# A change to a kernel

A Trainium2 kernel in raw Bass for eight cores. Each change is traced through the code before it is run; then its result is given, and at the end why.

## The inputs

From the reference program:

~~~python
D_MODEL = 1024
BATCH = 8
SEQ = 2048
DEPTH = 2
CHUNK = 64
N_MIXERS = 2
N_A = (DEPTH + 1) // 2
N_B = DEPTH // 2
GMLP_BLOCK = 128
D_GATE = 2 * D_MODEL
A_GROUPS = 8
A_GROUP_DIM = D_GATE // A_GROUPS
CONV_WIDTH = 3
D_FF = 4 * D_MODEL
LN_EPS = 1e-5
DEEPNORM_ALPHA = (2.0 * DEPTH) ** 0.25
DEEPNORM_BETA = (8.0 * DEPTH) ** -0.25
kernel_name = "hybrid_sgu_shortconv_deepnorm_trunk"
def setup_inputs(seed: int = 0) -> dict:
    key = jax.random.key(seed)
    ks = jax.random.split(key, 20)
    f32 = jnp.float32
    nrm = lambda k, shape, scale: jax.random.normal(k, shape, f32) * scale
    x = jax.random.normal(ks[0], (BATCH, SEQ, D_MODEL), f32)
    ln_g = 1.0 + nrm(ks[1], (DEPTH, 2, D_MODEL), 0.02)
    ln_b = nrm(ks[2], (DEPTH, 2, D_MODEL), 0.02)
    a_w_in = nrm(ks[3], (N_A, D_MODEL, 2 * D_GATE), D_MODEL ** -0.5)
    a_b_in = nrm(ks[4], (N_A, 2 * D_GATE), 0.02)
    a_v_g = 1.0 + nrm(ks[5], (N_A, D_GATE), 0.02)
    a_v_b = nrm(ks[6], (N_A, D_GATE), 0.02)
    a_w_s = nrm(ks[7], (N_A, A_GROUPS, GMLP_BLOCK, GMLP_BLOCK), GMLP_BLOCK ** -0.5)
    a_b_s = 1.0 + nrm(ks[8], (N_A, A_GROUPS, GMLP_BLOCK), 0.02)
    a_w_out = nrm(ks[9], (N_A, D_GATE, D_MODEL), DEEPNORM_BETA * D_GATE ** -0.5)
    a_b_out = nrm(ks[10], (N_A, D_MODEL), 0.02)
    b_w_in = nrm(ks[11], (N_B, D_MODEL, 3 * D_MODEL), D_MODEL ** -0.5)
    b_conv = nrm(ks[12], (N_B, CONV_WIDTH, D_MODEL), CONV_WIDTH ** -0.5)
    b_w_out = nrm(ks[13], (N_B, D_MODEL, D_MODEL), DEEPNORM_BETA * D_MODEL ** -0.5)
    mlp_w1 = nrm(ks[14], (DEPTH, D_MODEL, D_FF), D_MODEL ** -0.5)
    mlp_w2 = nrm(ks[15], (DEPTH, D_FF, D_MODEL), DEEPNORM_BETA * D_FF ** -0.5)
    return {"x": x, "ln_g": ln_g, "ln_b": ln_b,
            "a_w_in": a_w_in, "a_b_in": a_b_in, "a_v_g": a_v_g, "a_v_b": a_v_b,
            "a_w_s": a_w_s, "a_b_s": a_b_s, "a_w_out": a_w_out, "a_b_out": a_b_out,
            "b_w_in": b_w_in, "b_conv": b_conv, "b_w_out": b_w_out,
            "mlp_w1": mlp_w1, "mlp_w2": mlp_w2}
~~~

## The kernel

This version passes the check below. Parts that the changes do not touch are left out, as marked.

~~~python
from contextlib import ExitStack
import itertools
import numpy as np
import concourse.bass as bass
import concourse.mybir as mybir
from concourse.bass_utils import run_bass_kernel_spmd
F32 = mybir.dt.float32
BF16 = mybir.dt.bfloat16
AF = mybir.ActivationFunctionType
ALU = mybir.AluOpType
D = 1024
SEQ = 2048
NB = 8
TH = 1024
NT = TH // 128
ALPHA = float((2.0 * 2) ** 0.25)
# ... lines 17 to 21 left out
def _tblock(w, r0, nr, c0):
    nk = nr // 128
    return w[r0:r0 + nr, c0:c0 + 512].reshape(nk, 128, 512).transpose(1, 0, 2).reshape(128, nk * 512)
def prepare_weights(inp):
# ... lines 26 to 47 left out
    cols = np.zeros((128, 73), np.float32)
    cols[0::32, 72] = 1.0
    b_in = f(inp["a_b_in"])[0]
    cols[:, 0:16] = b_in[:2048].reshape(16, 128).T
    cols[:, 16:32] = f(inp["a_v_g"])[0].reshape(16, 128).T
    cols[:, 32:48] = f(inp["a_v_b"])[0].reshape(16, 128).T
    conv = f(inp["b_conv"])[0]
    for k in range(3):
        cols[:, 48 + k * 8:48 + (k + 1) * 8] = conv[k].reshape(8, 128).T
# ... lines 57 to 66 left out
    return {"wsm": wsm, "wbig": wbig, "cols": cols, "rows": rows, "wsT": wsT}
SM_BASE = {"a_u": 0, "b_in": 16, "w1_0": 24, "w1_1": 56}
BIG_BASE = {"a_v": 0, "a_out": 2, "w2_0": 4, "w2_1": 8, "b_out": 12, "b_in_c": 13, "b_in_h": 14}
NCOLS = 73
NSM = 7
G0 = 7
SM_SEQ = []
# ... lines 74 to 84 left out
SM_AT = {k[:3]: n for n, k in enumerate(SM_SEQ)}
BIG_AT = {k[:3]: n for n, k in enumerate(BIG_SEQ)}
class Tally:
# ... lines 88 to 91 left out
    def done(self, sem, *steps, by=1):
        v = self.count.get(sem, 0) + by
        self.count[sem] = v
        for k in steps:
            self.value[sem, k] = v
        return by
    def at(self, sem, step):
        return 16 if self.known is None else self.known[sem, step]
def f_jobs(n):
    groups = [list(range(G0))] + [list(range(a, min(a + 2, n))) for a in range(G0, n, 2)]
    return [(gi == 0, tb, k, i) for gi, grp in enumerate(groups) for tb in range(2) for k, i in enumerate(grp)]
def build_nc(known=None):
# ... lines 104 to 107 left out
    cols_d = nc.dram_tensor("cols", [128, NCOLS], F32, kind="ExternalInput")
# ... lines 109 to 119 left out
    done, at = tally.done, tally.at
    es = ExitStack()
    with es:
        def sb(name, shape, dt):
            return es.enter_context(nc.sbuf_tensor(name, shape, dt))
        xres = sb("xres", [128, NT, D], F32)
        xT = sb("xT", [128, 8, TH], BF16)
        H = sb("H", [128, 16, TH], BF16)
# ... lines 128 to 137 left out
        ones_bf = sb("ones_bf", [128, 128], BF16)
        ident = sb("ident", [128, 128], BF16)
        cols = sb("cols_sb", [128, NCOLS], F32)
# ... lines 141 to 145 left out
        part = [sb(f"part{i}", [128, 4], F32) for i in range(2)]
# ... lines 147 to 150 left out
        psum = [es.enter_context(nc.psum_tensor(f"ps{i}", [128, 512], F32)) for i in range(8)]
# ... lines 152 to 154 left out
        def S(name):
            if name not in sems:
                sems[name] = es.enter_context(nc.semaphore("s_" + name))
            return sems[name]
        bank_of = {}
# ... lines 160 to 162 left out
        ALL, VB, GB = tuple(range(8)), tuple(range(6)), (6, 7)
# ... lines 164 to 171 left out
        def xb_free(e, h, s, tt):
# ... lines 173 to 180 left out
            else:
                e.wait_ge(S("full"), at("full", ("T",) + old + (1,)))
# ... lines 183 to 198 left out
        def _(e):
            def bank(job, sem, step, ring=ALL):
                n = bank_n.get(ring, 0)
                bank_n[ring] = n + 1
                b = ring[n % len(ring)]
                if bank_emptied[b] is not None:
                    e.wait_ge(S(bank_emptied[b][0]), at(*bank_emptied[b]))
                bank_emptied[b] = (sem, step)
                bank_of[job] = b
                return psum[b]
            def transpose(h, s, tt, ring=ALL):
                xs = xb_slot(h, s, tt)
                if s == 0:
                    e.wait_ge(S("xb_cast"), at("xb_cast", tt))
                else:
                    e.wait_ge(S("xb_act"), at("xb_act", (h, s, tt)))
                for q in range(2):
                    ps = bank(("T", h, s, tt, q), "xT", (h, s, tt, q), ring)
                    for c in range(4):
                        ins = e.matmul(ps[:, c * 128:(c + 1) * 128],
                                       xb[xs][:, (4 * q + c) * 128:(4 * q + c + 1) * 128],
                                       ident[:], start=True, stop=True)
                    ins.then_inc(S("full"), done("full", ("T", h, s, tt, q)))
            def gemm_f(ps, w, tb, *steps):
# ... lines 223 to 228 stand in the diff
                    e.wait_ge(S("ws%d" % slot), at("ws%d" % slot, n))
                return [wsm[slot][:, kc, :] for kc in range(8)]
            def quarter_ready(key, q):
                n = BIG_AT[key]
                e.wait_ge(S("wb%d_%d" % (n % 4, q)), at("wb%d_%d" % (n % 4, q), n))
            def x_ready(h, s, tb):
                if (h, s) == (1, 0):
                    e.wait_ge(S("trx%d" % tb), at("trx%d" % tb, 3))
                    return
                mine = range(4 * tb, 4 * tb + 4)
                by_pe = [tt for tt in mine if not by_dma(h, s, tt)]
                if by_pe:
                    e.wait_ge(S("xT"), at("xT", (h, s, by_pe[-1], 1)))
                for tt in mine:
                    if by_dma(h, s, tt):
                        sem, step = moved_by_dma(h, s, tt)
                        e.wait_ge(S(sem), at(sem, step))
            def gate(h, p, g):
                if g == 0:
                    e.wait_ge(S("vn"), at("vn", (h, 2 * p + 1)))
                ps = bank(("g", h, p, g), "gate", (h, p, 2 * g + 1), GB)
                for j in range(2):
                    c = 2 * g + j
                    for i in range(2):
                        ins = e.matmul(ps[:, (2 * j + i) * 128:(2 * j + i + 1) * 128],
                                       vn(2 * p + i)[:, c * 128:(c + 1) * 128], wsT[:, g, :], start=True, stop=True)
                ins.then_inc(S("full"), done("full", ("g", h, p, g)))
            def open_with_bias(banks, rows):
                for i, ps in enumerate(banks):
# ... lines 258 to 275 stand in the diff
                    if (tt, cb) not in v_bank:
                        for c in range(4):
                            v_bank[tt, c] = bank(("v", h, tt, c), "v", (h, tt, c), VB if (h or tt > 1) else ALL)
                        open_with_bias([v_bank[tt, c] for c in range(4)], bhl[0])
                    key = ("av", h, cb // 2)
                    slot, e0 = BIG_AT[key] % 4, (cb % 2) * 8
                    ps = v_bank[tt, cb]
                    for kc in range(8):
                        if tt == 0 and kc % 4 == 0:
                            quarter_ready(key, (e0 + kc) // 4)
                        ins = e.matmul(ps[:], xT[:, kc, tt * 128:(tt + 1) * 128], wbig[slot][:, e0 + kc, :],
                                       start=False, stop=(kc == 7))
                    ins.then_inc(S("full"), done("full", ("v", h, tt, cb), ("big", BIG_AT[key], tt, cb % 2)))
                    if h == 0 and (tt, cb) == (2, 0):
                        e.wait_ge(S("wsT_clean"), at("wsT_clean", 0))
                        for j in range(2):
                            ps = bank(("b2", j), "bias2", j, GB)
                            for g in range(4):
                                ins = e.matmul(ps[:, g * 128:(g + 1) * 128], ones_bf[:], wsT[:, 4 * j + g, :],
                                               start=True, stop=True)
                            ins.then_inc(S("full"), done("full", ("b2", j)))
                    for p, g in gates_v(tt, cb):
                        gate(h, p, g)
                o_bank = {}
                for tt in range(NT):
                    if tt % 2 == 0:
                        for t, cb in itertools.product((tt, tt + 1), range(2)):
                            o_bank[t, cb] = bank(("ao", h, t, cb), "acc", ("ao", h, t, cb), VB)
                        open_with_bias([o_bank[t, cb] for t in (tt, tt + 1) for cb in range(2)], bhl[1])
                    for cb in range(2):
                        key = ("ao", h, cb)
                        slot = BIG_AT[key] % 4
                        ps = o_bank[tt, cb]
                        for kc in range(16):
                            if tt == 0 and kc % 4 == 0:
                                quarter_ready(key, kc // 4)
                            if cb == 0 and tt % 2 == 0 and kc % 4 == 0:
                                e.wait_ge(S("gated"), at("gated", (h, tt // 2, kc // 2 + 1)))
                            ins = e.matmul(ps[:], H[:, kc, tt * 128:(tt + 1) * 128], wbig[slot][:, kc, :],
                                           start=False, stop=(kc == 15))
                        ins.then_inc(S("full"), done("full", ("ao", h, tt, cb), ("big", BIG_AT[key], tt)))
                        for p, g in gates_o(tt, cb):
                            gate(h, p, g)
            def expand(h, l, g, tb):
                nm1 = "w1b" if l else "w1"
                sn = SM_AT[nm1, h, g]
                w = small(sn, tb == 0)
                ps = bank((nm1, h, g, tb), "relu", (nm1, h, g, tb))
                gemm_f(ps, w, tb, (nm1, h, g, tb), ("sm", sn, tb))
            def last_tile(nm2):
                for q, (c0, n) in enumerate(LAST):
                    slot, o = BIG_AT[nm2, 1, 2 + c0 // 512] % 4, c0 % 512
                    ps = bank((nm2, 1, 1, 7, q), "acc", (nm2, 1, 1, 7, q))
                    for kc in range(16):
                        ins = e.matmul(ps[:, 0:n], H[:, kc, 896:1024], wbig[slot][:, kc, o:o + n],
                                       start=(kc == 0), stop=(kc == 15))
                    ins.then_inc(S("full"), done("full", (nm2, 1, 1, 7, q)))
            def mlp(h, l):
                s = 1 if l == 0 else 3
                nm1, nm2 = ("w1", "w2") if l == 0 else ("w1b", "w2b")
                for fh in range(2):
                    for first, tb, k, i in f_jobs(16):
                        if l == 1 and fh == 0 and first and tb == 0:
                            continue
                        if first and k == 0:
                            x_ready(h, s, tb)
                        expand(h, l, fh * 16 + i, tb)
                        if fh == 0 and first and tb == 0 and k in (1, 4):
                            transpose(h, s, 6 if k == 1 else 7)
                    for tt in range(NT):
# ... lines 346 to 348 left out
                        for cb in range(2):
                            key = (nm2, h, 2 * fh + cb)
                            slot = BIG_AT[key] % 4
                            ps = bank((nm2, h, fh, tt, cb), "acc", (nm2, h, fh, tt, cb))
                            for kc in range(16):
                                if tt == 0 and kc % 4 == 0:
                                    quarter_ready(key, kc // 4)
                                if cb == 0 and tt in (0, 4):
                                    if kc == 0 and fh == 0 and tt == 0:
                                        e.wait_ge(S("sq_act"), at("sq_act", (nm1, h, G0 - 1, 0)))
                                    if kc == 0 and (tt == 4 or fh == 1):
                                        e.wait_ge(S("sq"), at("sq", (nm1, h, fh * 16 + 7, tt // 4)))
                                    if kc == 7 and tt == 0 and fh == 0:
                                        e.wait_ge(S("sq"), at("sq", (nm1, h, 7, 0)))
                                    if kc >= 8:
                                        e.wait_ge(S("sq"), at("sq", (nm1, h, fh * 16 + kc, tt // 4)))
                                ins = e.matmul(ps[:], H[:, kc, tt * 128:(tt + 1) * 128], wbig[slot][:, kc, :],
                                               start=(kc == 0), stop=(kc == 15))
                            ins.then_inc(S("full"), done("full", (nm2, h, fh, tt, cb), ("big", BIG_AT[key], tt)))
            def layer_b(h):
                kc_, kh_, ko_ = ("bc", h, 0), ("bh", h, 0), ("bo", h, 0)
                def from_big(key, dc, first):
                    slot, e0, c0 = BIG_AT[key] % 4, (dc // 4) * 8, (dc % 4) * 128
                    if first:
                        quarter_ready(key, e0 // 4)
                        quarter_ready(key, e0 // 4 + 1)
                    return [wbig[slot][:, e0 + kc, c0:c0 + 128] for kc in range(8)]
                def out_tile(tt):
                    slot = BIG_AT[ko_] % 4
                    for cb in range(2):
                        ps = bank(("bout", h, tt, cb), "acc", ("bout", h, tt, cb))
                        for kc in range(8):
                            if tt == 0 and kc % 4 == 0:
                                quarter_ready(ko_, cb * 2 + kc // 4)
                            if cb == 0 and tt in (0, 4) and kc % 7 == 0:
                                e.wait_ge(S("conv"), at("conv", (h, 6 + kc // 7, tt // 4)))
                            ins = e.matmul(ps[:], H[:, kc, tt * 128:(tt + 1) * 128], wbig[slot][:, cb * 8 + kc, :],
                                           start=(kc == 0), stop=(kc == 7))
                        ins.then_inc(S("full"), done("full", ("bout", h, tt, cb), ("big", BIG_AT[ko_], tt, cb)))
                for tb in range(2):
                    x_ready(h, 2, tb)
                    for dc in range(8):
                        ps = bank(("bc", h, dc, tb), "c_copy", (h, dc, tb))
                        gemm_f(ps, from_big(kc_, dc, tb == 0 and dc % 4 == 0), tb, ("bc", h, dc, tb),
                               ("big", BIG_AT[kc_], dc, tb))
                        ps = bank(("bh", h, dc, tb), "ch", (h, dc, tb))
                        gemm_f(ps, from_big(kh_, dc, tb == 0 and dc % 4 == 0), tb, ("bh", h, dc, tb),
                               ("big", BIG_AT[kh_], dc, tb))
                        sn = SM_AT["b", h, tb * 8 + dc]
                        ps = bank(("bb", h, dc, tb), "conv", (h, dc, tb))
                        gemm_f(ps, small(sn, True), tb, ("bb", h, dc, tb), ("sm", sn, 1))
                        if tb == 1 and dc % 2 == 1:
                            out_tile(dc // 2)
                for tt in range(4, NT):
                    out_tile(tt)
                x_ready(h, 3, 0)
                for i in range(G0):
# ... lines 406 to 414 stand in the diff
                layer_b(h)
                mlp(h, 1)
        @block.scalar
        def _(e):
            t1_free = [None] * 3
            def move_xT(h, s, tt):
                for q in range(2):
                    job = ("T", h, s, tt, q)
                    e.wait_ge(S("full"), at("full", job))
                    e.activation(out=xT[:, 4 * q:4 * q + 4, tt * 128:(tt + 1) * 128],
                                 in_=psum[bank_of[job]][:].rearrange("p (c t) -> p c t", c=4), func=AF.Copy).then_inc(
                        S("xT"), done("xT", (h, s, tt, q)))
            def root(name, h, tt):
                e.wait_ge(S("aggr"), at("aggr", (name, h, tt)))
                e.activation(out=rs[tt % 2][:], in_=mv[tt % 2][:, 1:2], func=AF.Sqrt, bias=EPS).then_inc(
                    S("root"), done("root", (name, h, tt)))
            def cast(h, s, tt, sem, step):
                xs = xb_slot(h, s, tt)
                xb_free(e, h, s, tt)
                e.wait_ge(S(sem), at(sem, step))
                e.activation(out=xb[xs][:], in_=xres[:, tt, :], func=AF.Copy).then_inc(
                    S("xb_act"), done("xb_act", (h, s, tt)))
            def spread(name, h, tt, in_, s, xs, n):
                e.wait_ge(S("mean"), at("mean", (name, h, tt)))
                ins = e.activation(out=xs, in_=in_, func=AF.Square, bias=nmean[tt % 2][:], accum_out=sqs[tt % 2][:])
                ins.then_inc(S("spread"), done("spread", (name, h, tt)))
            def spread_tile(name, h, s, tt):
                xb_free(e, h, s, tt)
                spread(name, h, tt, xres[:, tt, :], s, xb[xb_slot(h, s, tt)][:], D)
                e.wait_ge(S("spread"), at("spread", (name, h, tt)))
# ... lines 445 to 458 stand in the diff
                    if cb == 0 and tt >= 2:
                        e.wait_ge(S("vn"), at("vn", (h, tt - 2)))
                    if cb == 0 and tt == 1 and h == 0:
                        e.wait_ge(S("xb_cast"), at("xb_cast", 7))
                    if cb == 0 and tt == 1 and h == 1:
                        e.wait_ge(S("normed"), at("normed", ("w2b", 0, 7)))
                    e.activation(out=vraw[tt % 2][:, cb * 512:(cb + 1) * 512], in_=psum[bank_of[job]][:],
                                 func=AF.Gelu, accum_out=sums[tt % 2][:, cb:cb + 1]).then_inc(S("v"), done("v", (h, tt, cb)))
                    if cb == 3:
                        if tt == 0 and h == 1:
                            e.wait_ge(S("out1"), at("out1", (0, 7)))
                        if tt >= 6:
                            e.wait_ge(S("full"), at("full", ("g", h, 0, 7)))
                        spread("v", h, tt, vraw[tt % 2], 0, vn(tt), 2048)
                for tt in range(NT):
                    if tt >= 1:
                        cast(h, 1, tt - 1, "normed", ("ao", h, tt - 1))
                    if tt < 7:
                        spread_tile("ao", h, 1, tt)
                    else:
                        root("ao", h, tt)
            def relu(h, l, g, tb, reader):
                job = ("w1b" if l else "w1", h, g, tb)
                ts = len(t1_use) % 3
                t1_use[job] = ts
                e.wait_ge(S("full"), at("full", job))
                if t1_free[ts] is not None:
                    e.wait_ge(S(t1_free[ts][0]), at(*t1_free[ts]))
                e.activation(out=t1[ts][:], in_=psum[bank_of[job]][:], func=AF.Relu).then_inc(
                    S("relu"), done("relu", job))
                t1_free[ts] = (reader, job)
            def square(h, l, i):
                job = ("w1b" if l else "w1", h, i, 0)
                e.wait_ge(S("relu"), at("relu", job))
                e.activation(out=H[:, i, 0:512], in_=t1[t1_use[job]][:], func=AF.Square).then_inc(
                    S("sq_act"), done("sq_act", job))
            def mlp(h, l):
                s = 1 if l == 0 else 3
                nm1, nm2 = ("w1", "w2") if l == 0 else ("w1b", "w2b")
                for fh in range(2):
                    for first, tb, k, i in f_jobs(16):
                        if fh == 0 and first and tb == 0:
                            if l == 1:
                                continue
                            relu(h, l, i, tb, "sq_act")
                            square(h, l, i)
                            if k == 1:
                                move_xT(h, s, 6)
                            if k == 2:
                                cast(h, 1, 7, "normed", ("ao", h, 7))
                            if k == 4:
                                move_xT(h, s, 7)
# ... lines 511 to 518 left out
            def layer_b(h):
                def conv_in(dc, tb):
                    cs = dc % 2
                    e.wait_ge(S("full"), at("full", ("bc", h, dc, tb)))
                    if dc >= 2 or tb == 1:
                        e.wait_ge(S("ch"), at("ch", (h, dc - 2, tb) if dc >= 2 else (h, 6 + dc, 0)))
                    e.activation(out=scrB[0][:, cs * 512:(cs + 1) * 512], in_=psum[bank_of["bc", h, dc, tb]][:],
                                 func=AF.Copy).then_inc(S("c_copy"), done("c_copy", (h, dc, tb)))
                def conv_tap(dc, tb):
# ... lines 528 to 531 left out
                    e.activation(out=scrB[1][:, cs * 512:(cs + 1) * 512], in_=scrA[:, lo:lo + 512], func=AF.Identity,
                                 scale=cols[:, 64 + dc:65 + dc]).then_inc(S("tap"), done("tap", (h, dc, tb)))
# ... lines 534 to 536 left out
                    cast(h, 3, tt, "normed", ("bout", h, tt))
                def expand(i):
                    relu(h, 1, i, 0, "sq_act")
                    square(h, 1, i)
                for tb in range(2):
                    for dc in range(8):
                        conv_in(dc, tb)
                        conv_tap(dc, tb)
                        if tb == 0 and dc == 0:
                            cast(h, 2, 7, "normed", ("w2", h, 7))
                        if tb == 1 and dc % 2 == 1:
                            if dc >= 3:
                                cast_out(dc // 2 - 1)
                            spread_out(dc // 2)
                for tt in range(4, NT):
                    spread_out(tt)
                    cast_out(tt - 1)
                    if tt == 6:
                        expand(0)
                expand(1)
                expand(2)
                move_xT(h, 3, 6)
                expand(3)
                cast_out(7)
                expand(4)
# ... lines 562 to 568 stand in the diff
            for h in range(2):
                layer_a(h)
                mlp(h, 0)
                layer_b(h)
                mlp(h, 1)
        @block.vector
        def _(e):
            def statistics(name, h, tt, src, n, sem, steps):
                s = tt % 2
                for q in range(n):
                    e.wait_ge(S(sem), at(sem, steps[q]))
                    ins = e.bn_stats(st[s][:, q, :], src[:, q * 512:(q + 1) * 512])
                    ins.then_inc(S("stat"), done("stat", (name, h, tt, q)))
                e.wait_ge(S("stat"), at("stat", (name, h, tt, n - 1)))
                e.bn_aggr(mv[s][:], st[s][:, 0:n, :]).then_inc(S("aggr"), done("aggr", (name, h, tt)))
            def inverse(name, h, tt):
                s = tt % 2
                e.wait_ge(S("root"), at("root", (name, h, tt)))
                e.reciprocal(rs[s][:], rs[s][:]).then_inc(S("inv"), done("inv", (name, h, tt)))
            def mean(name, h, tt, n, width):
                s = tt % 2
                sem, step = ("v", (h, tt, 3)) if name == "v" else ("acc", (name, h, tt, 1))
                e.wait_ge(S(sem), at(sem, step))
                e.tensor_scalar(out=part[s][:, 0:n], in0=sums[s][:, 0:n], scalar1=-1.0 / width, scalar2=None,
                                op0=ALU.mult, op1=ALU.add, accum_out=nmean[s][:]).then_inc(
                    S("mean"), done("mean", (name, h, tt)))
            def accumulate(name, step, h, tt, cb, first, summed=False):
                job = step
                e.wait_ge(S("full"), at("full", job))
                z = xres[:, tt, cb * 512:(cb + 1) * 512]
                if summed:
                    ins = e.scalar_tensor_tensor(out=z, in0=z, scalar=ALPHA, in1=psum[bank_of[job]][:],
                                                 op0=ALU.mult, op1=ALU.add, accum_out=sums[tt % 2][:, cb:cb + 1])
                elif first:
                    ins = e.scalar_tensor_tensor(out=z, in0=z, scalar=ALPHA, in1=psum[bank_of[job]][:],
                                                 op0=ALU.mult, op1=ALU.add)
                else:
                    ins = e.tensor_tensor(z, z, psum[bank_of[job]][:], op=ALU.add)
                ins.then_inc(S("acc"), done("acc", job))
# ... lines 608 to 627 left out
            def last_tile(name):
                z, s = xres[:, 7, :], 1
                for q, (c0, n) in enumerate(LAST):
                    job = (name, 1, 1, 7, q)
                    e.wait_ge(S("full"), at("full", job))
                    e.tensor_tensor(z[:, c0:c0 + n], z[:, c0:c0 + n], psum[bank_of[job]][:, 0:n],
                                    op=ALU.add).then_inc(S("acc"), done("acc", job))
                    e.wait_ge(S("acc"), at("acc", job))
                    e.bn_stats(st[s][:, q, :], z[:, c0:c0 + n]).then_inc(S("stat"), done("stat", (name, 1, 7, q)))
                e.wait_ge(S("stat"), at("stat", (name, 1, 7, 2)))
                e.bn_aggr(mv[s][:], st[s][:, 0:3, :]).then_inc(S("aggr"), done("aggr", (name, 1, 7)))
                e.wait_ge(S("aggr"), at("aggr", (name, 1, 7)))
                e.wait_ge(S("out1"), at("out1", (1, 5)))
                for c0 in (0, 512):
                    zc = z[:, c0:c0 + 512]
                    e.scalar_tensor_tensor(out=zc, in0=zc, scalar=mv[s][:, 0:1], in1=lnc[:, 0, c0:c0 + 512],
                                           op0=ALU.subtract, op1=ALU.mult).then_inc(
                        S("centred"), done("centred", (name, 1, 7, c0)))
                    if c0 == 0:
                        inverse(name, 1, 7)
                        e.wait_ge(S("inv"), at("inv", (name, 1, 7)))
                    e.wait_ge(S("centred"), at("centred", (name, 1, 7, c0)))
                    e.scalar_tensor_tensor(out=scrB[1][:, c0:c0 + 512], in0=zc, scalar=rs[s][:],
                                           in1=lnc[:, 1, c0:c0 + 512], op0=ALU.mult, op1=ALU.add).then_inc(
                        S("normed"), done("normed", (name, 1, 7, c0)))
            def lnc_ready(idx, h):
# ... lines 654 to 662 stand in the diff
            def cast_x(tt):
                xs = xb_slot(0, 0, tt)
                e.wait_ge(S("x%d" % tt), at("x%d" % tt, (0, 0)))
                if tt >= 3:
                    e.wait_ge(S("full"), at("full", ("T", 0, 0, tt - 3, 1)))
                e.tensor_copy(xb[xs][:], xres[:, tt, :]).then_inc(S("xb_cast"), done("xb_cast", tt))
            def bias_rows(j):
                src = scrA[:, j * 512:(j + 1) * 512]
                low = scrB[1][:, 0:512]
                high = scrB[0].bitcast(BF16)[:, 0:512]
                for i in range(4):
                    e.wait_ge(S("row%d_%d" % (j, i)), 16)
                e.tensor_copy(high, src).then_inc(S("hl"), done("hl", (j, 0)))
                e.wait_ge(S("hl"), at("hl", (j, 0)))
                e.tensor_copy(low, high).then_inc(S("hl"), done("hl", (j, 1)))
                e.wait_ge(S("hl"), at("hl", (j, 1)))
                e.tensor_tensor(src, src, low, op=ALU.subtract).then_inc(S("hl"), done("hl", (j, 2)))
                e.wait_ge(S("hl"), at("hl", (j, 2)))
                e.tensor_tensor(low, low, src, op=ALU.subtract).then_inc(S("hl"), done("hl", (j, 3)))
                e.wait_ge(S("hl"), at("hl", (j, 3)))
                e.scalar_tensor_tensor(out=bhl[j][:], in0=low, scalar=cols[:, 72:73], in1=src, op0=ALU.mult,
                                       op1=ALU.add).then_inc(S("bhl"), done("bhl", j))
                e.wait_ge(S("bhl"), at("bhl", j))
            def spatial_bias():
                e.wait_ge(S("s_row"), at("s_row", 0))
                for g in range(8):
                    if g % 4 == 0:
                        e.wait_ge(S("full"), at("full", ("b2", g // 4)))
                    for j in range(2):
                        c = 2 * g + j
                        ins = e.scalar_tensor_tensor(
                            out=bias2[:, c, :], in0=psum[bank_of["b2", g // 4]][:, (g % 4) * 128:(g % 4 + 1) * 128],
                            scalar=cols[:, 32 + c:33 + c], in1=lnc[:, 1, g * 128:(g + 1) * 128],
                            op0=ALU.mult, op1=ALU.add)
                    if g % 4 == 3:
                        ins.then_inc(S("bias2"), done("bias2", g // 4))
# ... lines 699 to 710 left out
            def gate(h, p, g):
                ts = gate_n[0] % 3
                gate_n[0] += 1
                job = ("g", h, p, g)
                e.wait_ge(S("full"), at("full", job))
# ... lines 716 to 720 left out
                for j in range(2):
# ... lines 722 to 724 left out
                    e.scalar_tensor_tensor(out=t1[ts][:, sl].rearrange("p (i t) -> p i t", i=2),
                                           in0=psum[bank_of[job]][:, sl].rearrange("p (i t) -> p i t", i=2),
                                           scalar=cols[:, 16 + c:17 + c], in1=b2, op0=ALU.mult,
# ... lines 728 to 733 left out
            def layer_a(h):
                if h == 0:
                    for tt in range(4, NT):
                        cast_x(tt)
                    e.wait_ge(S("cols"), 16)
# ... lines 739 to 745 left out
                for tt, cb in v_jobs(h):
                    if h == 0 and (tt, cb) in ((0, 2), (1, 2)):
                        continue
# ... lines 749 to 780 left out
            def mlp(h, l):
                nm1, nm2 = ("w1", "w2") if l == 0 else ("w1b", "w2b")
                for fh in range(2):
                    for first, tb, k, i in f_jobs(16):
                        g = fh * 16 + i
                        if fh == 0 and first and tb == 0:
                            continue
                        job = (nm1, h, g, tb)
                        hidden = t1[t1_use[job]][:]
                        e.wait_ge(S("relu"), at("relu", job))
                        e.tensor_tensor(H[:, i, tb * 512:(tb + 1) * 512], hidden, hidden,
                                        op=ALU.mult).then_inc(S("sq"), done("sq", job))
# ... lines 793 to 808 left out
            def layer_b(h):
                def conv(dc, tb):
# ... lines 811 to 817 left out
                    e.wait_ge(S("full"), at("full", ("bh", h, dc, tb)))
                    e.wait_ge(S("c_copy"), at("c_copy", (h, dc, tb)))
                    e.tensor_tensor(scrA[:, lo:lo + 512], psum[bank_of["bh", h, dc, tb]][:],
# ... lines 821 to 828 left out
                    e.scalar_tensor_tensor(out=y, in0=scrA[:, lo - 1:lo + 511], scalar=cols[:, 56 + dc:57 + dc], in1=y,
# ... lines 830 to 832 left out
                    e.scalar_tensor_tensor(out=y, in0=scrA[:, lo - 2:lo + 510], scalar=cols[:, 48 + dc:49 + dc], in1=y,
                                           op0=ALU.mult, op1=ALU.add).then_inc(S("tap0"), done("tap0", (h, dc, tb)))
                    e.wait_ge(S("tap0"), at("tap0", (h, dc, tb)))
                    e.wait_ge(S("full"), at("full", ("bb", h, dc, tb)))
                    e.tensor_tensor(H[:, dc, tb * 512:(tb + 1) * 512], psum[bank_of["bb", h, dc, tb]][:], y,
# ... lines 838 to 866 left out
        def _(e):
            def load_small(n):
                slot = n % NSM
                if n >= NSM:
                    e.wait_ge(S("full"), at("full", ("sm", n - NSM, 1)))
# ... lines 872 to 876 left out
            def load_big(n, quarters):
                slot = n % 4
                for q in quarters:
                    if n >= 4:
                        e.wait_ge(S("full"), at("full", last_use(n - 4)))
                    sem = "wb%d_%d" % (slot, q)
                    e.dma_start(out=wbig[slot][:, 4 * q:4 * q + 4, :].rearrange("p a b -> p (a b)"),
                                in_=wbig_ap[BIG_SEQ[n][3]][:, q * 2048:(q + 1) * 2048]).then_inc(
                        S(sem), done(sem, n, by=16))
            def behind(h, s, tt):
                sem, step = moved_by_dma(h, s, tt)
                e.wait_ge(S(sem), at(sem, step))
            def load_smalls(name, h, i0, i1):
                for i in range(i0, i1):
                    load_small(SM_AT[name, h, i])
            gate_n = [0]
            def gate(h, p, g):
                ts = gate_n[0] % 3
                gate_n[0] += 1
                hs = H[:, 2 * g:2 * g + 2, p * 256:(p + 1) * 256]
                e.wait_ge(S("gate"), at("gate", (h, p, 2 * g + 1)))
                e.tensor_tensor(hs, t1[ts][:].rearrange("p (j t) -> p j t", j=2), hs, op=ALU.mult).then_inc(
                    S("gated"), done("gated", (h, p, g)))
            def power(h, tt):
                s = tt % 2
                e.wait_ge(S("var"), at("var", (h, tt)))
                e.tensor_tensor(rs[s][:], var[s][:], mhalf[:], op=ALU.pow).then_inc(
# ... lines 904 to 909 stand in the diff
                    for i in plan:
                        if i == "q":
                            load_big(BIG_AT["av", 0, q // 4], [q % 4])
                            q += 1
                        else:
                            load_small(SM_AT["u", 0, i])
                    while q < 8:
                        load_big(BIG_AT["av", 0, q // 4], [q % 4])
                        q += 1
                    e.dma_start(out=wsT[:].rearrange("p a b -> p (a b)"), in_=wsT_d.ap()).then_inc(S("wsT"), 16)
                else:
                    load_smalls("u", h, 7, 16)
                load_big(BIG_AT["ao", h, 0], range(4))
                e.wait_ge(S("mhalf"), at("mhalf", 0))
                for tt, cb in v_jobs(h):
                    if cb == 0 and (tt >= 2 or (h and tt == 1)):
                        before = [0, 1] if (h == 0 and tt == 2) else [tt - 1]
                        for p, g in gates_v(tt, 0):
                            gate(h, p, g)
                        for t in before:
                            power(h, t)
                    elif cb:
                        for p, g in gates_v(tt, cb):
                            gate(h, p, g)
# ... lines 934 to 987 left out
        def _(e):
            def load_x(h, part, tt):
                r0 = (h * NT + tt) * 128
                e.dma_start(out=xres[:, tt, :], in_=x_ap[r0:r0 + 128, :]).then_inc(
                    S("x%d" % tt), done("x%d" % tt, (h, part), by=16))
            def transpose(h, s, tt):
                sem, step = moved_by_dma(h, s, tt)
                e.wait_ge(S("xb_act"), at("xb_act", (h, s, tt)))
                reader = {1: ("v", h, 7, 3), 2: ("w1", h, 31, 1), 3: ("bb", h, 7, tt // 4)}[s]
                e.wait_ge(S("full"), at("full", reader))
                e.dma_start_transpose(out=xT[:, :, tt * 128:(tt + 1) * 128], in_=xb[xb_slot(h, s, tt)][:]).then_inc(
                    S(sem), done(sem, step, by=16))
            def transpose_tokens(tt):
                if tt == 0:
                    e.wait_ge(S("xh"), at("xh", 7))
                    e.wait_ge(S("full"), at("full", ("w1b", 0, 31, 1)))
                sem = "trx%d" % (tt // 4)
                e.dma_start_transpose(out=xT[:, :, tt * 128:(tt + 1) * 128],
# ... lines 1006 to 1011 left out
            def layer_a(h):
# ... lines 1013 to 1017 left out
                e.wait_ge(S("full"), at("full", ("g", h, 1, 7)))
# ... lines 1019 to 1023 left out
                e.wait_ge(S("full"), at("full", ("g", h, 2, 7)))
# ... lines 1025 to 1028 left out
            def mlp(h, l):
# ... lines 1030 to 1034 left out
                        transpose(h, 2, tt)
                    e.wait_ge(S("normed"), at("normed", ("w2", h, 7)))
                    load_ln(2, h)
                    for tt in range(6):
                        transpose(h, 3, tt)
                else:
                    e.wait_ge(S("normed"), at("normed", ("bout", h, 7)))
                    load_ln(3, h)
                    if h == 0:
                        for tt in range(NT):
                            transpose_tokens(tt)
                    for tt in range(NT):
                        o = tt % 2
                        r0 = (h * NT + tt) * 128
                        if (h, tt) == (1, 7):
                            for c0 in (0, 512):
                                e.wait_ge(S("normed"), at("normed", ("w2b", 1, 7, c0)))
                                e.dma_start(out=out_ap[r0:r0 + 128, c0:c0 + 512],
                                            in_=scrB[1][:, c0:c0 + 512]).then_inc(
                                    S("last%d" % (c0 // 512)), 16)
                            break
                        e.wait_ge(S("normed"), at("normed", ("w2b", h, tt)))
                        e.dma_start(out=out_ap[r0:r0 + 128, :], in_=scrB[o][:]).then_inc(
                            S("out%d" % o), done("out%d" % o, (h, tt), by=16))
                        if h == 0 and tt < 2:
# ... lines 1060 to 1065 stand in the diff
                for i in range(4):
                    r0 = 9 * 1024 + i * 512 if j == 0 else 8 * 1024 + (i % 2) * 512
                    e.dma_start(out=scrA[32 * i:32 * i + 2, j * 512:(j + 1) * 512],
                                in_=row_bc(r0, 512, parts=2)).then_inc(S("row%d_%d" % (j, i)), 16)
            e.dma_start(out=lnc[:, 1, :], in_=row_bc(11 * 1024, 1024)).then_inc(S("s_row"), done("s_row", 0, by=16))
            for h in range(2):
                layer_a(h)
                mlp(h, 0)
                mlp(h, 1)
            e.wait_ge(S("out0"), at("out0", (1, 6)))
            e.wait_ge(S("out1"), at("out1", (1, 5)))
            e.wait_ge(S("last0"), 16)
            e.wait_ge(S("last1"), 16)
    return nc if known is not None else tally.value
_NC_CACHE = {}
def _get_nc(layers):
    if layers not in _NC_CACHE:
        _NC_CACHE[layers] = build_nc(build_nc())
    return _NC_CACHE[layers]
def _run(layers, x, wts):
    nc = _get_nc(layers)
    in_maps = []
    for b in range(NB):
        m = {"x": np.ascontiguousarray(x[b])}
        m.update(wts)
# ... lines 1091 to 1103 left out
~~~

## The check

Each version is built for the chip and then run in the instruction-level simulator with its race detector on. The run must end, and the outputs must be finite and agree with the reference within bounds. A version can fail by a data race, a semaphore race, a deadlock, NaN or inf, wrong values, a read of memory that it has not written, or a refusal by the build. The simulator fills memory that was never written with NaN and refuses most reads of bytes that still belong to an earlier tile. The race detector takes semaphore waits and drains, with what follows from them, as order. Queue order serves between TensorE's matmuls and transposes, except in the row-tile case below; on another engine it does not order a compute instruction's write after an earlier compute instruction's read, whatever the distance. It also counts as data races, when nothing orders them, two engines on one PSUM bank and 32-partition quadrant, reads included; two matmuls from different row tiles of one tiling mode into one bank and quadrant; and two Pool instructions in which different Q7 cores both read or both write the same 16 partitions, the cores being counted from each operand's start partition. A wait on an engine's compute instruction covers its earlier compute instructions. Most reads of SBUF or PSUM bytes last written under another tensor's name are refused, padding included.

## Change 1, to the kernel above

~~~diff
--- before.py
+++ after.py
@@ -223,6 +223,30 @@
                 for kc in range(8):
                     ins = e.matmul(ps[:], w[kc], xT[:, kc, tb * 512:(tb + 1) * 512], start=(kc == 0), stop=(kc == 7))
                 ins.then_inc(S("full"), done("full", *steps))
+            def idle_products(n):
+                for _ in range(n):
+                    e.matmul(psum[7][:, 0:128], ones_bf[:], ones_bf[:], start=True, stop=True)
+            def first_blocks():
+                def part(i, a, c0, n, *steps):
+                    ps = bank(("u", 0, i, a), "u", (0, i, a))
+                    w = small(SM_AT["u", 0, i], a == 0)
+                    for kc in range(8):
+                        ins = e.matmul(ps[:, 0:n], w[kc], xT[:, kc, c0:c0 + n], start=(kc == 0), stop=(kc == 7))
+                    ins.then_inc(S("full"), done("full", ("u", 0, i, a), *steps))
+                for i in range(G0):
+                    if i == 0:
+                        e.wait_ge(S("xT"), at("xT", (0, 0, 3, 1)))
+                    part(i, 0, 0, 512)
+                    if i == 0:
+                        e.wait_ge(S("xT"), at("xT", (0, 0, 5, 1)))
+                    if i == 6:
+                        transpose(0, 0, 7)
+                    part(i, "a", 512, 256)
+                    if i == 5:
+                        transpose(0, 0, 6)
+                e.wait_ge(S("xT"), at("xT", (0, 0, 7, 1)))
+                for i in range(G0):
+                    part(i, "b", 768, 256, ("sm", SM_AT["u", 0, i], 1))
             def small(n, first):
                 slot = n % NSM
                 if first:
@@ -258,18 +282,18 @@
                     e.matmul(ps[:], ones_bf[32 * i:32 * i + 32, :], rows[32 * i:32 * i + 32, :], start=True, stop=False,
                              tile_position=(32 * i, 0))
             def layer_a(h):
+                if h == 0:
+                    first_blocks()
                 for first, tb, k, i in f_jobs(16):
+                    if first and h == 0:
+                        continue
                     if first and k == 0:
                         x_ready(h, 0, tb)
                     sn = SM_AT["u", h, i]
                     w = small(sn, tb == 0)
                     ps = bank(("u", h, i, tb), "u", (h, i, tb))
                     gemm_f(ps, w, tb, ("u", h, i, tb), ("sm", sn, tb))
-                    if first and tb == 0:
-                        if h == 0 and 3 <= k <= 6:
-                            transpose(0, 0, k + 1)
                 if h == 0:
-                    e.wait_ge(S("ones"), at("ones", 0))
                     e.wait_ge(S("bhl"), at("bhl", 1))
                 v_bank = {}
                 for tt, cb in v_jobs(h):
@@ -406,9 +430,12 @@
                     expand(h, 1, i, 0)
                     if i in (3, 5):
                         transpose(h, 3, 6 + i // 5)
+            e.wait_ge(S("ones"), at("ones", 0))
+            idle_products(40)
             e.wait_ge(S("ident"), at("ident", 0))
-            for tt in range(4):
-                transpose(0, 0, tt)
+            for tt in range(6):
+                transpose(0, 0, tt, tuple(range(7)))
+                idle_products(10)
             for h in range(2):
                 layer_a(h)
                 mlp(h, 0)
@@ -445,14 +472,28 @@
                 e.activation(out=rs[tt % 2][:], in_=sqs[tt % 2][:], func=AF.Sqrt, scale=1.0 / D, bias=EPS).then_inc(
                     S("root"), done("root", (name, h, tt)))
             def layer_a(h):
+                def gelu_part(i, a, c0, n):
+                    job = ("u", 0, i, a)
+                    e.wait_ge(S("full"), at("full", job))
+                    e.activation(out=H[:, i, c0:c0 + n], in_=psum[bank_of[job]][:, 0:n], func=AF.Gelu,
+                                 bias=cols[:, i:i + 1]).then_inc(S("u"), done("u", (0, i, a)))
+                if h == 0:
+                    for i in range(G0):
+                        gelu_part(i, 0, 0, 512)
+                        if i == 6:
+                            move_xT(0, 0, 7)
+                        gelu_part(i, "a", 512, 256)
+                        if i == 5:
+                            move_xT(0, 0, 6)
+                    for i in range(G0):
+                        gelu_part(i, "b", 768, 256)
                 for first, tb, k, i in f_jobs(16):
+                    if first and h == 0:
+                        continue
                     job = ("u", h, i, tb)
                     e.wait_ge(S("full"), at("full", job))
                     e.activation(out=H[:, i, tb * 512:(tb + 1) * 512], in_=psum[bank_of[job]][:], func=AF.Gelu,
                                  bias=cols[:, i:i + 1]).then_inc(S("u"), done("u", (h, i, tb)))
-                    if first and tb == 0:
-                        if h == 0 and 3 <= k <= 6:
-                            move_xT(0, 0, k + 1)
                 for tt, cb in v_jobs(h):
                     job = ("v", h, tt, cb)
                     e.wait_ge(S("full"), at("full", job))
@@ -562,7 +603,7 @@
                 expand(5)
                 move_xT(h, 3, 7)
                 expand(6)
-            for tt in range(4):
+            for tt in range(6):
                 if tt == 0:
                     e.wait_ge(S("cols"), 16)
                 move_xT(0, 0, tt)
@@ -654,9 +695,9 @@
                 e.wait_ge(S("lncg"), at("lncg", (h, idx)))
                 e.wait_ge(S("lncb"), at("lncb", (h, idx)))
             def load_and_identity():
+                e.memset(ones_bf[:], 1.0).then_inc(S("ones"), done("ones", 0))
                 e.memset(t1[0][:, 0:128], 1.0).then_inc(S("one"), done("one", 0))
                 e.memset(scrA[:, 0:1024], 0.0).then_inc(S("zeroed"), done("zeroed", 0))
-                e.memset(ones_bf[:], 1.0).then_inc(S("ones"), done("ones", 0))
                 e.memset(mhalf[:], -0.5).then_inc(S("mhalf"), done("mhalf", 0))
                 e.wait_ge(S("diag"), at("diag", 0))
                 e.tensor_copy(ident[:], t1[0][:, 0:128]).then_inc(S("ident"), done("ident", 0))
@@ -904,6 +945,7 @@
                     S("power"), done("power", (h, tt)))
             def layer_a(h):
                 if h == 0:
+                    e.wait_ge(S("x3"), at("x3", (0, 0)))
                     load_smalls("u", 0, 0, 7)
                     plan = [7, "q", 8, 9, "q", 10, "q", 11, 12, "q", 13, "q", 14, 15]
                     q = 0
@@ -1060,6 +1102,8 @@
                             load_x(1, 0, tt)
             e.dma_start(out=cols[:], in_=cols_d.ap()).then_inc(S("cols"), 16)
             for tt in range(NT):
+                if tt == 6:
+                    e.wait_ge(S("ws4"), at("ws4", 4))
                 load_x(0, 0, tt)
             e.wait_ge(S("zeroed"), at("zeroed", 0))
             for j in range(2):
~~~

### Trace

1. The hunks in order.
   - PE helpers: `idle_products` writes `psum[7][:, 0:128]`. `first_blocks` cuts the first seven u blocks into xT columns 0:512 (step 0), 512:768 ("a") and 768:1024 ("b"), with transposes 6 and 7 among them.
   - PE `layer_a`: the first group is skipped for h=0, and the "ones" wait leaves.
   - PE start: wait "ones", 40 idle products, wait "ident", then six transposes on ring (0..6) with 10 idle products after each.
   - ACT: `gelu_part` in place of the first group, and moves 6 and 7 relocated.
   - ACT start: six moves instead of four.
   - DVE: the `ones_bf` memset goes first.
   - Pool: waits x3 before `load_smalls("u", 0, 0, 7)`.
   - SP: waits ws4 before loading x6.

2. Idle products. Operands are `ones_bf[:]` twice, bf16 [128,128], giving a [128,128] fp32 product inside one bank, so they are legal. Are the bytes written first? `e.wait_ge(S("ones"), at("ones", 0))` precedes them, and the DVE memset carries that increment. The later removed wait is therefore covered by this earlier one on the same engine. The products carry no increment, and nobody reads them.

3. Does another engine touch bank 7 meanwhile? The six transposes use `tuple(range(7))`: T0 takes 0,1; T1 2,3; T2 4,5; T3 6,0; T4 1,2; T5 3,4. Bank 7 is first allocated later by a PE matmul. Queue order covers two full-array TensorE writes, and the ACT reader waits on "full". Bank 7 stays PE-only during the idle products.

4. Bank reuse at the start. T3's second half (bank 0) waits `xT (0,0,0,0)`, which ACT produces in its loop `for tt in range(6)`. ACT waits only cols and "full" there. `bank_emptied` is shared over rings, so ALL inherits the right consumers.

5. Ring ALL through `first_blocks`, from n=0: (0,0) bank 0 waits T3 q1; (0,a) bank 1 waits T4 q0; (1,0) 2; (1,a) 3; (2,0) 4; (2,a) 5; (3,0) 6; (3,a) 7 with no emptier; (4,0) bank 0 waits u(0,0,0). Then (5,0) 2, (5,a) 3, T6 4,5, (6,0) 6, T7 7,0, (6,a) 1. The b parts take 2..7 and 0. Step names `("u", (0, i, a))` match `done("u", (0, i, a))` on ACT.

6. ACT order against PE order. PE issues (5,0), (5,a), T6, (6,0), T7, (6,a), b0..b6. ACT takes gelu (5,0), (5,a), move 6, (6,0), move 7, (6,a), b0..b6. They are identical, so no wait on ACT is for a job that PE issues behind something ACT has yet to free.

7. xT reads. Columns 0:512 follow `xT (0,0,3,1)`, 512:768 follow `(0,0,5,1)`, and 768:1024 follow `(0,0,7,1)`. Moves 6 and 7 write 768:1024 while the 0 and "a" parts read below 768, so the bytes are disjoint. Later groups have `first` False and take no `x_ready`, but PE has already waited on tile 7.

8. Weights. `small(..., a == 0)` waits ws only on part 0; "a" and "b" compare unequal to 0. A slot is refilled on `("sm", n - NSM, 1)`, now counted at part b, the last reader. The key `("sm", sn, 0)` no longer exists for i<7; the printed refill uses only 1. PE closures calling `small` before its definition resolve at call time, and the local `part` shadows nothing outside.

9. Dropped keys: `("u", (0, i, 0))` remains, but `("u", (0, i, 1))` is gone for i<7, both on "u" and "full". A surviving `at` on it would stop the second build. The printed code names none. Need any hidden gate line wait on u? Gate data flows ACT u, then ACT v, `vn`, PE gate, DVE gate, Pool gate, and a wait covers earlier instructions of its engine, so a u wait is unnecessary there. Lines 716 to 720, 739 to 745 and 749 to 780 are left out; nothing is concluded from them.

10. Loads: could the new waits circle? SP loads x0..x5, then waits ws4. Pool waits x3, then loads smalls 0..6. x3 does not depend on Pool, so ws4 arrives and x6, x7 follow. DVE `cast_x(6)` waits x6 and T3, and `cast_x(7)` waits x7 and T4; T3 and T4 come before `first_blocks`. PE needs cast 6 only after (5,a). No cycle.

11. Could different increments meet those waits? The next ws4 increment is block 11, loaded after "full" of ("sm",4,1), which needs xT tile 7, hence x7, hence the SP wait. x3's next increment is far behind Pool's first loads. Both waits are for a full 16 from a single DMA; the Trainium skill page "DMA: Bandwidth & Descriptors" says only the full 16 means that all data landed.

12. xb slots. `cast_x(tt)` for tt≥3 waits `("T", 0, 0, tt - 3, 1)`, still issued in increasing tt, so slot reuse is unchanged. The `ones_bf` memset moved ahead of t1 and scrA touches none of their bytes.

13. Shift of ring ALL. Formerly 16 T halves + 32 u = 48 allocations, so v began at bank 0. Now 4 T halves + 21 + 18 u = 43, so bank 3: v tt=0 gets 3,4,5,6 and tt=1 gets 7,0,1,2. VB for tt=2 starts at 0..3 and waits on v (0,1,1), (0,1,2), (0,1,3), (0,0,0). Has PE issued (1,3) before (2,0)? Formerly b2, issued at (2,0), used bank 7, emptied by v (0,1,3); the passing order must therefore place (1,3) earlier. For the same reason ACT could reach v (1,3) without b2. No new cycle.

14. Does the shift disturb row tiles? `open_with_bias` may meet a bank last opened by another row tile: bank 3 by tile 0 (v tt=0), then tile 3 (v tt=2). The wait on v (0,0,0) goes through ACT's read, itself behind PE's "full". That is a semaphore chain rather than queue order.

15. Transition to `mlp(0,0)`: ALL is at 51, bank 3. VB has made 24+16=40 allocations, so banks 0..3 hold ao 6 and 7. The first expand now waits acc (ao,7,1), formerly (ao,6,0). DVE's acc for tile 7 follows PE products already issued and ACT work on tile 6, whose transposes up to 5 are DMA; cast 7 is not needed for it. T6 then gets banks 5,6, whose consumers have also been issued. Inside ALL, waits reach back eight allocations, so later phases keep their shape. For h=1 the same reasoning applies.

16. Weighing: every printed wait has a producer that can run first. The riskiest new access is the idle writing of bank 7 together with the shifted banks; `transpose(0, 0, tt, tuple(range(7)))` and the wait on `bank_emptied[b]` close it. The residue is a hidden use of a dropped u key, which would be a build failure. The forecast is a pass.

Verdict before the run: it passes the check (chance of passing: 85 in 100).

### Result

The version passed the check. It also gave the right result on a Trainium2 chip.

## Why change 1 passed

A near version failed with a data race:

~~~text
PsumBankConflict: PSUM bank conflict (core 0): Activation READ(ps7) and the earlier PE WRITE(ps7) both use PSUM bank 7, partitions 0-31, and nothing orders them: the earlier instruction is PE instruction #112 and engine Activation is only synchronized with PE instructions through #102.
Prior Instruction I-163 :  PE Matmult out=[dt.float32@ps7_set:[[512, 128], [1, 128]]] in=[dt.bfloat16@ones_bf_set:[[128, 128], [1, 128]], dt.bfloat16@ones_bf_set:[[128, 128], [1, 128]]] start_tensor_calc=True stop_tensor_calc=True tile_size=(128, 128) tile_position=(0, 0) 
[cut]
~~~

From that version to this one:

~~~diff
--- before.py
+++ after.py
@@ -435,5 +435,5 @@
             e.wait_ge(S("ident"), at("ident", 0))
             for tt in range(6):
-                transpose(0, 0, tt)
+                transpose(0, 0, tt, tuple(range(7)))
                 idle_products(10)
             for h in range(2):
~~~

The likeliest place to break was bank 7. `e.matmul(psum[7][:, 0:128], ones_bf[:], ones_bf[:], start=True, stop=True)` takes no bank from a ring, waits for no emptier and increments nothing, so bank 7 must have no other user while these products run.

`transpose(0, 0, tt, tuple(range(7)))` ensures that: the twelve halves take banks 0 to 6, then 0 to 4. Ring ALL first hands out bank 7 for the "a" part of block 3, after the last idle product.

With `transpose(0, 0, tt)` tile 3 takes banks 6 and 7. Counting matmuls from 1, 40 idle products and three rounds of 18 end at 94. Tile 3's transposes are then 95 to 102, and its idle products are 103 to 112. That fits the message: Activation, reading ps7 (likely `move_xT` on tile 3's second half), is synchronized through #102, and #112 is the last product of that round.

The rule is in the message, and the Trainium skill page "PSUM — Partial Sum Buffer" agrees: two engines on one bank and quadrant need an order. That page reports `PSUM_COLLISION` for it on a chip; the near version on a chip is not run.

The trace in hindsight. The forecast was right. Step 3 decided it, with step 16 naming the same line: it lists the banks of the seven-bank ring and finds bank 7 free of ACT. One clause of step 8 is false: the local `part` does shadow an outer name, the list `part = [sb(f"part{i}", [128, 4], F32) for i in range(2)]`. It is harmless, because nothing in `first_blocks` uses that list and the name is local to it.

Recounted: 4 + 21 + 18 = 43 allocations before v, 51 before `mlp`, and 24 + 16 = 40 on VB, as steps 13 and 15 say.

Step 9 rested on left-out lines for any surviving use of the dropped u keys; the build and run settle that. Step 13 inferred the order of `v_jobs`, which is not printed, from the passing kernel's bias products. That shows (1,3) ahead of (2,0), but not ahead of whichever job of tile 2 comes first and takes its banks; the run closes this too.

To carry over. When filler matmuls write a fixed PSUM bank outside the bank rotation, run the rotation by hand over the whole time they are issued, and check that no other engine still reads or writes that bank.
